# A change to a kernel

A Trainium2 kernel in raw Bass. Each change is traced through the code before it is run; then its result is given, and at the end why.

## The inputs

From the reference program:

~~~python
D_MODEL = 1024
BATCH = 1
SEQ = 2048
DEPTH = 1
GRID_W = 64
CTX_LEN = 256
DN_HEADS = 4
DN_HEAD_DIM = 128
DN_WIDTH = DN_HEADS * DN_HEAD_DIM
DN_CHUNK = 64
DN_CONV_W = 3
HY_WIDTH = 256
HY_BANDS = 16
HY_EMB = 1 + 2 * HY_BANDS
HY_ORDER = 64
HY_CONV_W = 3
HY_TARGET = 1e-2
HY_FAST = 0.3
HY_SLOW = 1.5
SC_WIDTH = 256
SC_CONV_W = 3
N_BRANCH = 3
A_COLS = 4 * DN_WIDTH + 4 * DN_HEADS
B_OFF = A_COLS
C_OFF = B_OFF + 3 * HY_WIDTH
G_OFF = C_OFF + 3 * SC_WIDTH
N_IN = G_OFF + N_BRANCH * D_MODEL
N_EXPERTS = 16
CAPACITY_FACTOR = 2
EXPERT_FF = 768
NORM_EPS = 1e-6
kernel_name = "hybrid_deltanet_hyena_shortconv_ecmoe_diffusion"
~~~

The reference program's inputs, by name, type and shape:

~~~text
x: float32 [1, 2048, 1024]
c: float32 [1, 1024]
ctx: float32 [1, 256, 1024]
c_ctx: float32 [1024]
ada_w: float32 [1, 1024, 6144]
ada_b: float32 [1, 6144]
norm1_g: float32 [1, 1024]
norm2_g: float32 [1, 1024]
w_in: float32 [1, 1024, 6672]
dn_conv_w: float32 [1, 3, 1536]
dn_a_log: float32 [1, 2, 4]
dn_dt_bias: float32 [1, 2, 4]
dn_norm_g: float32 [1, 128]
hy_conv_w: float32 [1, 3, 768]
hy_conv_b: float32 [1, 768]
hy_w1: float32 [1, 33, 64]
hy_b1: float32 [1, 64]
hy_w2: float32 [1, 64, 64]
hy_b2: float32 [1, 64]
hy_w3: float32 [1, 64, 512]
hy_freq: float32 [1, 64]
hy_d_bias: float32 [1, 256]
sc_conv_w: float32 [1, 3, 256]
w_branch_a: float32 [1, 512, 1024]
w_branch_b: float32 [1, 256, 1024]
w_branch_c: float32 [1, 256, 1024]
w_out: float32 [1, 1024, 1024]
router_w: float32 [1, 1024, 16]
exp_w_gate: float32 [1, 16, 1024, 768]
exp_w_up: float32 [1, 16, 1024, 768]
exp_w_down: float32 [1, 16, 768, 1024]
final_norm_g: float32 [1024]
~~~

## The kernel

This version passes the check below. Parts that the changes do not touch are left out, as marked.

~~~python
import math
from contextlib import ExitStack
import numpy as np
import concourse.bass as bass
from concourse import mybir
F32 = mybir.dt.float32
U32 = mybir.dt.uint32
ALU = mybir.AluOpType
ACT = mybir.ActivationFunctionType
AXX = mybir.AxisListType.X
ds = bass.ds
P = 128
# ... lines 13 to 87 left out
    earlier = lambda half: ((p[:, None, None] % NE == e) & (p[:, None, None] // NE + 8 * half < t)).reshape(P, 17 * NE)
# ... lines 89 to 95 left out
def build(nc, A, out, stop=99):
# ... lines 97 to 106 left out
    with ExitStack() as top:
# ... lines 108 to 119 left out
        def plainly(eng):
            eng.sem_inc(settled, 1)
# ... lines 122 to 128 left out
        with ExitStack() as st:
# ... lines 130 to 150 left out
            with nc.Block() as block:
# ... lines 152 to 263 left out
                def _(pe):
# ... lines 265 to 278 left out
                    with pe.Fori(0, 2) as i:
                        for c in range(4):
                            b, v, l = c % 2, c // 2, c % 2
                            if l == 0:
                                pe.wait_ge(f_in[v], i * 32 + 32)
                                pe.wait_ge(l3_ok, i * 8 + v * 4 + 4)
                                plainly(pe)
                                pe.matmul(PS[4][0:64, :], w1[:, :], feat[:, v, :], start=True, stop=True).then_inc(l_mm, 1)
                            else:
                                pe.wait_ge(l_sin, i * 4 + v * 2 + 1)
                                plainly(pe)
# ... lines 290 to 690 left out
        with ExitStack() as st:
# ... lines 692 to 732 left out
            with nc.Block() as block:
                @block.sync
                def _(sp):
# ... lines 736 to 746 left out
                    def step(it, w, inverse, more):
# ... lines 748 to 752 left out
                        for e in es:
                            sp.wait_ge(o_ok, item(it, e) + 2)
                            sp.dma_start(o_d[e % 2][ds(chunk(it, e), 1), :, :, :].rearrange("a p h t -> p (a h) t"),
                                         O[:, e, :, :]).then_inc(o_st[e], 16)
                            if more:
                                load(it, e + 4, values, ldv)
                    all_steps(sp, step)
                    for q in range(4):
                        sp.wait_ge(o_st[q], 16 * (STEPS // 2 + 1))
                @block.tensor
                def _(pe):
                    def mm4(bank, lhsT, rhs):
                        for h in heads:
                            last = pe.matmul(b4(bank)[:, h, :], lhsT[:, h, :], rhs[:, h, :], start=True, stop=True)
                        return last
                    def differences(it, e, first=False):
                        pe.wait_ge(gS_ok, item(it, e + 1))
                        if not first:
                            pe.wait_ge(fin_ok, item(it, e - 1))
                        for h in heads:
                            pe.matmul(b4(0)[:, h, :], gS[:, 0, h, :], tri[:, UI, :], start=True, stop=False)
                            last = pe.matmul(b4(0)[:, h, :], gS[:, 1, h, :], tri[:, LI, :], start=False, stop=True)
                        last.then_inc(diff_mm, 1)
                    def key_products(it, e):
                        for d in range(2):
                            q = (e + d) % 4
                            pe.wait_ge(ldk[q], it * 32 + (e // 4 * 32 + 32))
                            mm4(1 + d, kT[:, q], kT[:, q]).then_inc(kk_mm, 1)
                    def query_products(it, e):
                        pe.wait_ge(E_ok, inverse_no(it, e))
                        mm4(3, kT[:, e % 4], qT[:, e % 4])
                        mm4(0, kT[:, (e + 1) % 4], qT[:, (e + 1) % 4]).then_inc(kq_mm, 1)
                    def pair_turn(it, e):
                        pe.wait_ge(nc_ok, inverse_no(it, e))
                        for h in heads:
                            last = pe.transpose(b4(1)[:, h, :], Nc[:, h, :], eye[:, :])
                        last.then_inc(pair_mm, 1)
                    def merges(it, e):
                        for l in range(NL):
                            b = LEVELS[l]
                            for x in halves:
                                if l == 0:
                                    pe.wait_ge(T0_ok, inverse_no(it, e))
                                    pe.wait_ge(at_ok, item(it, e + 1))
                                else:
                                    pe.wait_ge(up_ok, merge(it, e, l - 1, x))
                                for h in own(x):
                                    last = pe.matmul(b4(x)[:, h % 2, :], Nc[:, h, :], mixed(T, b, h, 1, 0), start=True, stop=True)
                                last.then_inc(P_mm, 1)
                                pe.wait_ge(Tq_ok, merge(it, e, l, x))
                                for h in own(x):
                                    last = pe.transpose(b4(2 + x)[:, 2 + h % 2, :], Tq[:, h, :], eye[:, :])
                                last.then_inc(T_tr, 1)
                            for x in halves:
                                pe.wait_ge(P_ok, merge(it, e, l, x))
                                pe.wait_ge(TT_ok, merge(it, e, l, x))
                                for h in own(x):
                                    last = pe.matmul(b4(2 + x)[:, h % 2, :], TTm[:, h, :], E1[:, h, :], start=True, stop=True)
                                last.then_inc(U_mm, 1)
                        for x in halves:
                            pe.wait_ge(up_ok, merge(it, e, NL - 1, x))
                            for d in range(2):
                                for h in own(x):
                                    last = pe.transpose(b4(x)[:, 2 * d + h % 2, :], T[:, d, h, :], eye[:, :])
                            last.then_inc(F_tr, 1)
                    differences(0, 0, True)
                    key_products(0, 0)
                    query_products(0, 0)
                    pair_turn(0, 0)
                    merges(0, 0)
                    def step(it, w, inverse, more):
                        es, nx = (2 * w, 2 * w + 1), 2 * w + 2
                        for e in es:
                            d = e % 2
                            pe.wait_ge(s_ok, item(it, e))
                            pe.wait_ge(o_ok, item(it, e))
                            mm4(4 + 2 * d, kT[:, e], S[:, d])
                            mm4(5 + 2 * d, qT[:, e], S[:, d]).then_inc(kS_mm, 1)
                        if inverse:
                            differences(it, nx)
# ... lines 833 to 843 stand in the diff
                            pe.wait_ge(v_ok, item(it, e))
                            pe.wait_ge(kd_ok, item(it, e))
                            pe.wait_ge(o1_ok, item(it, e))
                            mm4(5 + 2 * d, kN[:, e], V[:, d])
                            mm4(4 + 2 * d, AT[:, e], V[:, d]).then_inc(upd_mm, 1)
                        if inverse:
                            merges(it, nx)
                    all_steps(pe, step)
                @block.scalar
                def _(act):
                    act.preload_act_table_set("natural_log_exp_and_others")
                    def inverses(it, e, first=False):
                        act.wait_ge(diff_mm, inverse_no(it, e))
                        if not first:
                            act.wait_ge(Em_ok, item(it, e - 1))
                        act.activation(E[:, :, :].rearrange("p h c -> p (h c)"), PS[0][:, :], ACT.Exp).then_inc(E_ok, 1)
                        for l in range(NL):
                            b = LEVELS[l]
                            for x in halves:
                                if l == 0:
                                    act.wait_ge(T0_ok, inverse_no(it, e))
                                else:
                                    act.wait_ge(up_ok, merge(it, e, l - 1, x))
                                act.activation(Tq[:, 2 * x:2 * x + 2, :].rearrange("p h (n t b) -> p (h n) t b", t=2, b=b), mixed(T, b, 2 * x, 2, 1),
                                               ACT.Copy).then_inc(Tq_ok, 1)
                            for x in halves:
                                act.wait_ge(T_tr, merge(it, e, l, x))
                                act.activation(TTm[:, 2 * x:2 * x + 2, :].rearrange("p h c -> p (h c)"), PS[2 + x][:, 2 * P:4 * P], ACT.Copy).then_inc(TT_ok, 1)
                        for x in halves:
                            act.wait_ge(F_tr, item(it, e + x))
                            act.activation(TTF[:, :, 2 * x:2 * x + 2, :], PS[x][:, :].rearrange("p (d h c) -> p d h c", d=2, c=P), ACT.Copy).then_inc(fin_ok, 1)
                    inverses(0, 0, True)
                    def scaled(it, e):
                        act.wait_ge(kS_mm, item(it, e))
                        act.wait_ge(o_st[e], it * 16 + 16)
                        for h in heads:
                            col = egc[:, ds(chunk(it, e), 1), e % 2 * 4 + h:e % 2 * 4 + h + 1].rearrange("p a h -> p (a h)")
                            last = act.activation(O[:, e, h, :], b4(5 + 2 * (e % 2))[:, h, :], ACT.Copy, scale=col)
                        last.then_inc(o1_ok, 1)
                    def step(it, w, inverse, more):
                        for e in (2 * w, 2 * w + 1):
                            scaled(it, e)
                        if inverse:
                            inverses(it, 2 * w + 2)
                    all_steps(act, step)
                @block.gpsimd
                def _(pool):
                    def decays(it, e):
                        if e >= 2:
                            pool.wait_ge(E_ok, inverse_no(it, e - 2))
                            plainly(pool)
                        pool.tensor_tensor(gS[:, e % 2], mask4(tri[:, SL - e % 2, :]), per_token(g_all, it, e), ALU.mult).then_inc(gS_ok, 1)
                    def masked(it, e):
                        pool.wait_ge(E_ok, inverse_no(it, e))
                        pool.tensor_tensor(AT[:, e % 4], E[:, :, :], mask4(tri[:, UI + e % 2, :]), ALU.mult).then_inc(Em_ok, 1)
# ... lines 899 to 904 stand in the diff
                        pool.wait_ge(ldv[q], it * 32 + (e // 4 * 32 + 32))
                        plainly(pool)
                        pool.tensor_tensor(kN[:, q], kN[:, q], per_token(erest, it, e), ALU.mult).then_inc(kd_ok, 1)
                    decays(0, 0)
                    decays(0, 1)
                    identity(0, 0, True)
                    for stage, first in ((masked, 0), (decayed_keys, 0), (decays, 2)):
                        for e in range(2):
                            stage(0, first + e)
                    def step(it, w, inverse, more):
                        es, nx = (2 * w, 2 * w + 1), (2 * w + 2, 2 * w + 3)
                        if inverse:
                            identity(it, nx[0])
                        for e in es:
                            pool.wait_ge(r1_ok, item(it, e))
                            pool.tensor_tensor(R[:, e % 2], vN[:, e], R[:, e % 2], ALU.subtract).then_inc(r_ok, 1)
                        if inverse:
                            for e in nx:
                                masked(it, e)
                        for e in es:
                            plainly(pool)
                            pool.tensor_tensor(S[:, e % 2], S[:, e % 2], per_token(etot, it, e), ALU.mult).then_inc(sx_ok, 1)
                        if inverse:
                            for e in nx:
                                decayed_keys(it, e)
                        if more:
                            for e in nx:
                                decays(it, e + 2)
                    all_steps(pool, step)
                @block.vector
                def _(dve):
                    dve.sem_inc(o_ok, 2)
                    for q in range(4):
                        dve.sem_inc(o_st[q], 16)
                    for d in range(2):
                        dve.memset(S[:, d], 0.0).then_inc(s_ok, 1)
                    dve.wait_ge(lv_in, 32)
                    def gram(it, e):
                        for d in range(2):
                            dve.wait_ge(kk_mm, item(it, e + d))
                            dve.wait_ge(Em_ok, item(it, e + d))
                            for h in heads:
                                col = beta[:, ds(chunk(it, e + d), 1), d * 4 + h:d * 4 + h + 1].rearrange("p a h -> p (a h)")
                                last = dve.scalar_tensor_tensor(N2[:, d, h, :], AT[:, (e + d) % 4, h, :], col, b4(1 + d)[:, h, :], ALU.mult, ALU.mult)
                        last.then_inc(n_ok, 1)
                        dve.wait_ge(n_ok, inverse_no(it, e))
                        dve.tensor_tensor(Nc[:, :, :], N2[:, 0], N2[:, 1], ALU.add).then_inc(nc_ok, 1)
                    def pairs(it, e):
                        dve.wait_ge(pair_mm, inverse_no(it, e))
                        dve.tensor_tensor(E1[:, :, :], b4(1), mask4(pair[:, :]), ALU.mult).then_inc(pair_off, 1)
                        dve.wait_ge(pair_off, inverse_no(it, e))
                        dve.wait_ge(eye_ok, inverse_no(it, e))
                        t = mixed(T, 1, 0, HEADS, 0)
                        dve.tensor_tensor(t, t, E1[:, :, :].rearrange("p h (n t b) -> p (h n) t b", t=2, b=1), ALU.subtract).then_inc(T0_ok, 1)
                    def attention(it, e):
                        dve.wait_ge(kq_mm, inverse_no(it, e))
                        for d in range(2):
                            dve.tensor_tensor(AT[:, (e + d) % 4], AT[:, (e + d) % 4], b4((3, 0)[d]), ALU.mult).then_inc(at_ok, 1)
                    def state_added(it, e):
                        d = e % 2
                        dve.wait_ge(upd_mm, item(it, e))
                        dve.wait_ge(sx_ok, item(it, e))
                        dve.tensor_tensor(S[:, d], S[:, d], b4(5 + 2 * d), ALU.add).then_inc(s_ok, 1)
                    def output_added(it, e):
                        dve.wait_ge(o1_ok, item(it, e))
                        dve.tensor_tensor(O[:, e], O[:, e], b4(4 + 2 * (e % 2)), ALU.add).then_inc(o_ok, 1)
                    def merges(it, e, between):
                        for l in range(NL):
                            b = LEVELS[l]
                            for x in halves:
                                dve.wait_ge(P_mm, merge(it, e, l, x))
                                dve.tensor_tensor(E1[:, 2 * x:2 * x + 2, :], b4(x)[:, 0:2, :], lv[:, l, :].unsqueeze(1).to_broadcast([P, 2, P]),
                                                  ALU.mult).then_inc(P_ok, 1)
                            if between and l < 4:
                                (state_added, output_added)[l % 2](it, e - 2 + l // 2)
                            for x in halves:
                                dve.wait_ge(U_mm, merge(it, e, l, x))
                                t = mixed(T, b, 2 * x, 2, 0)
                                dve.tensor_tensor(t, t, PS[2 + x][:, 0:2 * P].rearrange("p (n t b) -> p n t b", t=2, b=b), ALU.subtract).then_inc(up_ok, 1)
                    gram(0, 0)
# ... lines 985 to 987 left out
                    def step(it, w, inverse, more):
                        es, nx = (2 * w, 2 * w + 1), 2 * w + 2
# ... lines 990 to 992 left out
                        if inverse:
                            gram(it, nx)
# ... lines 995 to 997 left out
                        if inverse:
                            pairs(it, nx)
                            attention(it, nx)
                            merges(it, nx, True)
# ... lines 1002 to 1015 left out
        with ExitStack() as st:
# ... lines 1017 to 1025 left out
            with nc.Block() as block:
# ... lines 1027 to 1056 left out
                def _(act):
# ... lines 1058 to 1060 left out
                    with act.Fori(0, 2) as h:
                        for u, (kind, n) in enumerate(kinds):
                            sl = slice(n * TW, (n + 1) * TW)
                            if kind == 5:
                                act.wait_ge(ch_ok, h * NT + n + 1)
                                act.wait_ge(yc_ok, h * NT + n + 1)
                                plainly(act)
# ... lines 1068 to 1071 left out
                            plainly(act)
                            src = PS[u % 4][:, :]
                            if kind < 3:
                                if kind == 2:
                                    act.wait_ge(zc_ok, h * NT + n + 1)
                                    act.wait_ge(z_tr, h * NT + n) if n else None
                                    plainly(act)
# ... lines 1079 to 1096 left out
                def _(pool):
                    pool.sem_inc(zc_ok, 2)
                    with pool.Fori(0, 2) as h:
                        for n in range(NT):
                            pool.wait_ge(z_ok, h * NT + n + 1)
                            plainly(pool)
# ... lines 1103 to 1365 left out
        with ExitStack() as st:
# ... lines 1367 to 1372 left out
            with nc.Block() as block:
# ... lines 1374 to 1385 left out
                def _(pool):
                    with pool.Fori(0, 2) as i:
                        for b in range(2):
                            for h in range(2):
                                pool.wait_ge(y_ok1, i * 4 + b * 2 + h + 3)
                                plainly(pool)
# ... lines 1392 to 1704 left out
        with ExitStack() as st:
# ... lines 1706 to 1730 left out
            with nc.Block() as block:
# ... lines 1732 to 1937 left out
                def _(pool):
                    def gather(e, b, ready):
                        pool.tensor_copy(idc[:, b, :], idxP[:, :, e].rearrange("p j a -> p (j a)")).then_inc(id_ok, 1)
                        pool.wait_ge(id_ok, ready)
                        plainly(pool)
# ... lines 1943 to 1948 left out
                    with pool.Fori(0, NE // 2) as i:
                        for b in range(2):
                            at = i * 2 + b
                            gather(ds((at + 1) % NE, 1), 1 - b, at + 2)
                            for j in range(2):
                                pool.wait_ge(ye_ok, at * 4 + j * 2 + 2)
                                plainly(pool)
# ... lines 1956 to 2014 left out
~~~

## The check

Each version is built for the chip and then run in the instruction-level simulator with its race detector on. The run must end, and the outputs must be finite and agree with the reference within bounds. A version can fail by a data race, a semaphore race, a deadlock, NaN or inf, wrong values, a read of memory that it has not written, or a refusal by the build. The simulator fills memory that was never written with NaN and refuses most reads of bytes that still belong to an earlier tile.

## Change 1, to the kernel above

~~~diff
--- before.py
+++ after.py
@@ -833,11 +833,12 @@
                             key_products(it, nx)
                         else:
                             pe.wait_ge(fin_ok, item(it, nx - 1))
+                        if inverse:
+                            query_products(it, nx)
                         for e in es:
                             pe.wait_ge(r_ok, item(it, e))
                             mm4(4 + 2 * (e % 2), TTF[:, e % 2], R[:, e % 2]).then_inc(TR_mm, 1)
                         if inverse:
-                            query_products(it, nx)
                             pair_turn(it, nx)
                         for e in es:
                             d = e % 2
@@ -899,6 +900,7 @@
                     def identity(it, e, first=False):
                         if not first:
                             pool.wait_ge(F_tr, item(it, e - 1))
+                            plainly(pool)
                         pool.tensor_copy(T[:, :, :, :].rearrange("p d h c -> p (d h) c"), eye[:, :].unsqueeze(1).to_broadcast([P, 2 * HEADS, P])).then_inc(eye_ok, 1)
                     def decayed_keys(it, e):
                         q = e % 4
~~~

### Trace

1. The diff has two hunks. Hunk 1, PE `step`: `query_products(it, nx)` moves from after the two `TR_mm` groups to before them, under its own `if inverse`. It touches PSUM banks 3 and 0, `kT`, `qT`, the wait on `E_ok` and the increment of `kq_mm`. Hunk 2, Pool `identity`: `plainly(pool)` is added after the `F_tr` wait when `first` is false. It touches semaphore `settled` only.

2. Numbering first. `item` is defined in left-out lines. `gS_ok` is awaited at `item(it, e + 1)` after decays 0 and 1, which fits item(0, e) = e + 1. In the prologue `fin_ok` and `F_tr` each gain two. In the first step nx = 2, so `fin_ok >= item(0, 1)` = 2, which means both halves of the previous pair.

3. Does the earlier wait on `E_ok` close a cycle? PE now stops at `pe.wait_ge(E_ok, inverse_no(it, e))` before issuing `TR_mm`. ACT raises `E_ok` after `scaled` for both es, then `diff_mm`, then `Em_ok >= item(it, nx - 1)`. `scaled` needs `kS_mm`, which PE issued at the top of the step, and `o_st[e]` from the store four items back. `diff_mm` comes from `differences`, already issued. `Em_ok` at 2 comes from the Pool prologue at nx = 2, and from the previous step's `masked` later.

4. Pool as a link in that cycle: `identity` waits on `F_tr`, raised in the previous `merges`. Subtraction waits on `r1_ok`, then raises `r_ok`. The lines raising `r1_ok` are left out (DVE 990 to 992). ACT's Exp needs neither this step's `r_ok` nor its `TR_mm`. Pool's `masked(nx)` needs `E_ok` and comes after the subtraction, so PE at its new stop holds back no one who feeds `E_ok`. The suspected cycle does not close.

5. The `gS_ok` and `ldk` waits belong to `differences` and `key_products`, which preceded the `TR_mm` groups before the change too. For nx = 2, gS 2 and 3 come from the prologue; in a middle trip they come from the `decays` at the end of the preceding Pool step. Neither needs this step's TR.

6. Is bank 3 free at the earlier point? Its users in the previous `merges`: ACT copies the transposes to `TTm`, covered by the PE wait on `TT_ok`. DVE subtracts `PS[2 + x]`, covered by `up_ok` at `merge(it, e, NL - 1, x)` for both halves before `F_tr`. The earlier DVE `attention` read is covered by `at_ok` at l = 0. All these are PE waits that already stand before the new place.

7. Is bank 0 free? `differences` waits for `fin_ok` before overwriting the F transposes. Exp then reads bank 0, and `query_products` waits for exactly that through `E_ok` before its `mm4(0, ...)`. The product in bank 0 is next read by `attention` and next written by merges x = 0, after `at_ok >= item(it, nx + 1)`. TR uses banks 4 and 6, so no overlap appears. `start=True` on every product leaves no dependence on old written-bits.

8. Operands: `kT` slots nx % 4 and (nx + 1) % 4 had their `ldk` waits in `key_products`. At w = 1, nx = 4 uses slots 0 and 1 with 64 in the first trip. That `qT` shares `ldk` fits the 32 per item; `load` is left out. `key_products` already ran before TR. The wait for `qT` is the same PE wait as before, as no later `ldk` wait stood between.

9. Do consumers lose an ordering? `kq_mm` is awaited only by `attention`, after `gram` and `pairs`. It used to imply TR complete on PE. The DVE lines using `TR_mm` are left out, but `TR_mm` is still raised by the TR group. AT is multiplied after `gram` read it on DVE, with `n_ok` awaited. The `TTF` overwrite waits on `F_tr`, raised after TR on PE; the Trainium skill states that matmuls complete in program order. `pair_turn` keeps its place and its `nc_ok` wait.

10. On the last step, with `inverse` false, the new block is skipped and the `else` wait on `fin_ok` still guards `TTF`.

11. Hunk 2: `settled` is raised by several engines, and no printed line waits on it. The F_tr wait still precedes the T overwrite on the same sequencer, so the increment releases nobody to touch T. The inverse-step additions are few. Lines 122 to 128 are left out.

12. Weighing: the riskiest new access is the earlier write of bank 0, closed by `pe.wait_ge(E_ok, inverse_no(it, e))`; bank 3 closes by `up_ok` and `TT_ok`. The forecast is a pass, with left-out load and DVE lines as the remaining doubt.

Verdict before the run: it passes the check (chance of passing: 92 in 100).

### Result

The version passed the check. It also gave the right result on a Trainium2 chip.

## Why change 1 passed

A near version failed with a data race:

~~~text
PsumBankConflict: PSUM bank conflict (core 0): DVE READ(bank1) and the earlier PE WRITE(bank1) both use PSUM bank 1, partitions 0-31, and nothing orders them: the earlier instruction is PE instruction #1381 and engine DVE is only synchronized with PE instructions through #1377.
Prior Instruction I-4955 :  PE Matmult out=[dt.float32@bank1_set+384:[[512, 128], [1, 128]]] in=[dt.float32@eye_set:[[128, 128], [1, 128]], dt.float32@Nc_set+384:[[512, 128], [1, 128]]] start_tensor_calc=True stop_tensor_calc=True is_transpose=True tile_size=(128, 128) tile_position=(0, 0)  update:S[pair_mm]++1
[cut]
~~~

From that version to this one:

~~~diff
--- before.py
+++ after.py
@@ -839,4 +839,5 @@
                             pe.wait_ge(r_ok, item(it, e))
                             mm4(4 + 2 * (e % 2), TTF[:, e % 2], R[:, e % 2]).then_inc(TR_mm, 1)
+                        if inverse:
                             pair_turn(it, nx)
                         for e in es:
~~~

The moved `query_products` overwrites bank 0, which ACT's Exp reads as `PS[0]`. The wait that keeps the write behind that read, `pe.wait_ge(E_ok, inverse_no(it, e))`, stands inside it and moves with it. Bank 3 was released in the previous `merges` through the waits on `at_ok`, `TT_ok` and `up_ok`. `E_ok` needs nothing from this step's `TR_mm`, so the earlier stop closes no cycle.

The other delicate place is the `if inverse:` left directly above `pair_turn(it, nx)`. In the near version it is missing, and by its indentation `pair_turn` becomes part of the `for e in es` body. It then runs once per `e`, so `pair_mm` gains two per step with an inverse. The DVE wait for `inverse_no(it, e)` can then be met too early, and nothing orders the extra transposes with DVE.

The message fits: the writer is a transpose of `Nc` into `bank1_set+384`, head 3, updating `pair_mm`. DVE is synchronized through #1377 and the write is #1381, four transposes on. The DVE read is likely `b4(1)` in `pairs`. The deciding rule, that two engines' accesses to one bank need an order, is in the message and in the Trainium skill's PSUM page; the repeated call comes from the code.

The trace in hindsight. The forecast was right. Steps 3, 4, 6 and 7 decided it: `E_ok` does not depend on this step's `TR_mm`, and banks 3 and 0 are free at the new place. Step 8 inferred the `qT` load count while `load` is left out, and step 9 leaned on unseen DVE lines around `TR_mm`; step 11 noted that lines near `settled` are left out. The passing run settles these for the simulator, and the chip gave the right result as well. Step 9 says that `pair_turn` "keeps its place and its `nc_ok` wait", but does not name the retained `if inverse:` that keeps it out of the loop, the point the near version broke.

To carry over. When a call is moved out of a conditional block that follows a loop, check that the calls left behind still have their `if` and have not joined the loop body, and count their semaphore increments per step. For the moved call, check that its bank's release wait moves with it or already stands before the new place, and does not depend on work now issued after it.
